# A change to a kernel

A Trainium2 kernel in Tile for eight cores. Each change is traced through the code before it is run; then its result is given, and at the end why.

## The inputs

From the reference program:

~~~python
D_MODEL = 1024
BATCH = 1
SEQ = 1024
DEPTH = 1
A_HEADS = 4
A_HEAD_DIM = 64
A_WIDTH = A_HEADS * A_HEAD_DIM
IDX_HEADS = 4
IDX_DIM = 64
TOPK_MAX = 256
B_GROUPS = 4
B_WIDTH = 256
B_GROUP_DIM = B_WIDTH // B_GROUPS
CHUNK = 128
C_HEADS = 4
C_HEAD_DIM = 32
C_V_DIM = 2 * C_HEAD_DIM
C_WIDTH = C_HEADS * C_V_DIM
N_BRANCH = 3
D_FF = 4 * D_MODEL
Q_BLOCK = 128
EPS = 1e-6
NEG = -1e30
IN_SIZES = (
    A_WIDTH, A_WIDTH, A_WIDTH,
    IDX_HEADS * IDX_DIM, IDX_DIM, IDX_HEADS,
    2 * B_WIDTH,
    C_HEADS * 2 * C_HEAD_DIM,
    C_HEADS * 2 * C_HEAD_DIM,
    C_WIDTH,
    N_BRANCH * D_MODEL,
)
N_IN = sum(IN_SIZES)
kernel_name = "hybrid_dsa_gmlp_diffattn_gated"
_first_inputs = setup_float32
_narrow_inputs = setup_float32
~~~

The reference program's inputs, by name, type and shape, before any split over the cores:

~~~text
x: bfloat16 [1, 1024, 1024]
attn_norm_g: bfloat16 [1, 1024]
w_in: bfloat16 [1, 1024, 5444]
idx_k_norm_g: bfloat16 [1, 64]
idx_k_norm_b: bfloat16 [1, 64]
sgu_norm_g: bfloat16 [1, 256]
sgu_norm_b: bfloat16 [1, 256]
sgu_w_s: bfloat16 [1, 4, 128, 128]
sgu_b_s: bfloat16 [1, 4, 128]
diff_lambda: bfloat16 [1, 4, 32]
diff_subln_g: bfloat16 [1, 64]
w_branch_a: bfloat16 [1, 256, 1024]
w_branch_b: bfloat16 [1, 256, 1024]
w_branch_c: bfloat16 [1, 256, 1024]
w_out: bfloat16 [1, 1024, 1024]
mlp_norm_g: bfloat16 [1, 1024]
w_ff1: bfloat16 [1, 1024, 4096]
w_ff2: bfloat16 [1, 4096, 1024]
final_norm_g: bfloat16 [1024]
~~~

## The kernel

This version passes the check below.

~~~python
import numpy as np
import ml_dtypes
import concourse.bass as bass
import concourse.tile as tile
from concourse import mybir
from concourse.masks import make_identity
F32 = mybir.dt.float32
F16 = mybir.dt.float16
BF = mybir.dt.bfloat16
I16 = mybir.dt.int16
AF = mybir.ActivationFunctionType
OP = mybir.AluOpType
AX = mybir.AxisListType
ALL = [list(range(8))]
EPS = 1e-6
NEGV = -(2.0 ** 100)
UT, UK = 2.0 ** 60, 2.0 ** 80
def input_shard_spec():
    return {"x": (None, ("core_a", "core_b", "hbm"), None)}
def kernel(tc, ins, outs):
    nc = tc.nc
    V, A, G, PE, SY = nc.vector, nc.scalar, nc.gpsimd, nc.tensor, nc.sync
    pos = np.arange(1024)
    cap_t = np.where(pos[None, :] <= pos[:, None], 16256.0, -16256.0)
    cap_d = nc.inline_tensor(cap_t.astype(ml_dtypes.bfloat16), name="cap_tbl")
    p = np.arange(128)
    tri_t = np.concatenate([np.where(p[None, :] <= p[:, None], 0.0, NEGV), np.where(p[None, :] >= p[:, None], 0.0, NEGV)], axis=1)
    tri_d = nc.inline_tensor(tri_t.astype(ml_dtypes.bfloat16), name="tri_tbl")
    from contextlib import ExitStack
    es = ExitStack()
    cp = es.enter_context(tc.tile_pool(name="cp", bufs=1))
    wp = es.enter_context(tc.tile_pool(name="wp", bufs=10))
    sp = es.enter_context(tc.tile_pool(name="sp", bufs=3))
    st = es.enter_context(tc.tile_pool(name="st", bufs=4))
    ps = es.enter_context(tc.psum_pool(name="ps", bufs=2))
    def after(ld, target):
        tc.add_manual_dep(ld.ins, target.ins.name, mybir.DependencyInfo(mybir.DependencyClass.Sync, mybir.DependencyReason.DATA), reason="order of loads")
    w_in = ins["w_in"][0]
    loads = []
    def ld(dst, src):
        i = SY.dma_start(out=dst, in_=src)
        loads.append(i)
        return i
    def throttle(n):
        if len(loads) > n:
            after(loads[-1], loads[-1 - n])
    def wt():
        return wp.tile([128, 8, 512], BF, name="w", tag="w")
    def wcols(t, o, a, b):
        return ld(t[:, :, o:o + b - a], w_in[:, a:b].rearrange("(k p) n -> p k n", p=128))
    xt = cp.tile([128, 1024], BF, name="xt")
    ld(xt[:], ins["x"][0])
    g12 = cp.tile([16, 128], BF, name="g12")
    ld(g12[0:8, :], ins["attn_norm_g"][0].rearrange("(k p) -> k p", p=128))
    ld(g12[8:16, :], ins["mlp_norm_g"][0].rearrange("(k p) -> k p", p=128))
    w_idx = wt()
    wcols(w_idx, 0, 768, 1092)
    kgb = cp.tile([128, 2], BF, name="kgb")
    for i in range(2):
        ld(kgb[64 * i:64 * i + 64, 0:1], ins["idx_k_norm_g"].rearrange("a d -> d a"))
        ld(kgb[64 * i:64 * i + 64, 1:2], ins["idx_k_norm_b"].rearrange("a d -> d a"))
    w_qk = wt()
    wcols(w_qk, 0, 1604, 2116)
    w_cv = wt()
    wcols(w_cv, 0, 2116, 2372)
    pid = SY.partition_id()
    tri = cp.tile([128, 2, 128], BF, name="tri")
    ld(tri[:], tri_d[:].rearrange("p (a b) -> p a b", a=2))
    cap = cp.tile([128, 1024], BF, name="cap")
    ika = cp.tile([128, 8, 128], F16, name="ika")
    cr = cp.tile([128, 8, 128], F16, name="cr")
    yr = cp.tile([128, 8, 64], F16, name="yr")
    kva = cp.tile([128, 8, 520], F16, name="kva")
    es.enter_context(tc.manual_schedule(engines={mybir.EngineType.PE, mybir.EngineType.Activation, mybir.EngineType.DVE, mybir.EngineType.Pool}))
    ecc = ExitStack()
    cc = ecc.enter_context(tc.collective(replica_groups=ALL, shared_outs=[ika[:], cr[:], yr[:], kva[:]], sems=4))
    warm = cp.tile([128, 512], BF, name="warm")
    V.memset(warm[:], 0.5)
    kqT = cp.tile([34, 2, 8, 128], F16, name="kqT")
    G.memset(kqT[32:34, 1, :, :], 256.0)
    mpad = cp.tile([128, 8, 34], F16, name="mpad")
    G.memset(mpad[:], 0.0)
    zt = cp.tile([128, 128], BF, name="zt")
    G.memset(zt[:], 0.0)
    wa0 = st.tile([128, 1], F32, name="wa0")
    A.activation(wa0[:], warm[:, 0:1], AF.Square)
    mhalf = cp.tile([128, 4], F32, name="mhalf")
    G.memset(mhalf[:], -0.5)
    idb = cp.tile([128, 128], BF, name="idb")
    make_identity(nc, idb[:])
    idf = cp.tile([128, 128], F16, name="idf")
    make_identity(nc, idf[:])
    ones = cp.tile([128, 1024], BF, name="ones")
    vaug = cp.tile([128, 8, 65], F16, name="vaug")
    kvm = cp.tile([128, 520], F16, name="kvm")
    def warmup(n, tag="O"):
        pw = ps.tile([128, 512], F32, name="pw", tag=tag)
        for _ in range(n):
            PE.matmul(pw[:], warm[:, 0:128], warm[:], start=True, stop=True)
    warmup(6)
    def rstd_of(ss, n, mul):
        m = st.tile([128, n], F32, name="rs_m", tag=f"rs_m{n}")
        V.tensor_scalar(m[:], ss, mul, EPS, OP.mult, OP.add)
        r = st.tile([128, n], F32, name="rs_r", tag=f"rs_r{n}")
        G.tensor_tensor(r[:], m[:], mhalf[:, 0:n], OP.pow)
        return r
    def rstd_two(s):
        m = st.tile([128, 1], F32, name="rs_m", tag="rs_m1")
        V.tensor_scalar(m[:], s[:, 0:1], s[:, 1:2], EPS, OP.add, OP.add)
        r = st.tile([128, 1], F32, name="rs_r", tag="rs_r1")
        G.tensor_tensor(r[:], m[:], mhalf[:, 0:1], OP.pow)
        return r
    def transpose4(src, ident, dt):
        t = ps.tile([128, 4, 128], dt, name="tp", tag="T")
        for k in range(4):
            PE.transpose(t[:, k, :], src[:, k * 128:(k + 1) * 128], ident[:])
        return t
    def bcast(ap, shape):
        return ap.to_broadcast(shape)
    j1 = sp.tile([128, 1024], BF, name="j1", tag="junk", bufs=1)
    s1 = st.tile([128, 2], F32, name="s1")
    A.activation(j1[:, 0:512], xt[:, 0:512], AF.Square, scale=1.0 / 32, accum_out=s1[:, 0:1])
    V.scalar_tensor_tensor(j1[:, 512:1024], xt[:, 512:1024], 1.0 / 1024, xt[:, 512:1024], OP.mult, OP.mult, accum_out=s1[:, 1:2])
    r1 = rstd_two(s1)
    tg = ps.tile([128, 16], BF, name="tg", tag="T")
    PE.transpose(tg[:], g12[:], idb[0:16, 0:16])
    gT = cp.tile([128, 16], F32, name="gT")
    A.copy(gT[:], tg[:])
    warmup(3)
    xh = cp.tile([128, 1024], F16, name="xh")
    V.tensor_scalar(xh[:], xt[:], r1[:], None, OP.mult)
    hT = cp.tile([128, 8, 128], F16, name="hT")
    th = [ps.tile([128, 5, 128], F16, name="th", tag="T") for _ in range(2)]
    for k in (5, 6, 7):
        PE.transpose(th[1][:, k - 5, :], xh[:, k * 128:(k + 1) * 128], idf[:])
    for k in range(5):
        PE.transpose(th[0][:, k, :], xh[:, k * 128:(k + 1) * 128], idf[:])
    for k in (5, 6, 7):
        A.activation(hT[:, k, :], th[1][:, k - 5, :], AF.Copy, scale=gT[:, k:k + 1])
    for a, b in ((0, 3), (3, 5)):
        V.tensor_tensor(hT[:, a:b, :], th[0][:, a:b, :], bcast(gT[:, a:b].unsqueeze(2), [128, b - a, 128]), OP.mult)
    pik = ps.tile([128, 512], F32, name="pik", tag="O")
    for k in range(8):
        PE.matmul(pik[:, 0:68], hT[:, k, :], w_idx[:, k, 256:324], start=(k == 0), stop=(k == 7))
    bst = st.tile([128, 6], F32, name="bst")
    V.bn_stats(bst[:], pik[:, 0:64])
    mv = st.tile([128, 2], F32, name="mv")
    V.bn_aggr(mv[:], bst[:])
    rk = rstd_of(mv[:, 1:2], 1, 1.0)
    piq = ps.tile([128, 512], F32, name="piq", tag="O")
    for c in range(2):
        for k in range(8):
            PE.matmul(piq[:, c * 128:c * 128 + 128], w_idx[:, k, c * 128:c * 128 + 128], hT[:, k, :], start=(k == 0), stop=(k == 7))
    qiT = cp.tile([128, 2, 128], F16, name="qiT")
    A.activation(qiT[:].rearrange("p c t -> p (c t)"), piq[:, 0:256], AF.Copy, scale=2.0 ** -6)
    kn = sp.tile([128, 2, 64], F16, name="kn", bufs=1)
    V.tensor_scalar(kn[:], bcast(pik[:, 0:64].unsqueeze(1), [128, 2, 64]), mv[:, 0:1], rk[:], OP.subtract, OP.mult)
    tk = ps.tile([128, 128], F16, name="tk", tag="T")
    PE.transpose(tk[:], kn[:].rearrange("p a d -> p (a d)"), idf[:])
    pc = ps.tile([128, 512], F32, name="pc", tag="O")
    for k in range(8):
        PE.matmul(pc[:], hT[:, k, :], w_qk[:, k, :], start=(k == 0), stop=(k == 7))
    ikm = cp.tile([128, 128], F16, name="ikm")
    i_ikm = V.tensor_scalar(ikm[:], tk[:], kgb[:, 0:1], kgb[:, 1:2], OP.mult, OP.add)
    inc = cc.remote_dma_broadcast_einops(ika[:], ikm[:], remote_sem=cc.sems[0], repeat="R p f -> S p R f")
    cc.wait_inc(cc.sems[0], inc, acquire=[ika[:]])
    wi = cp.tile([128, 4], F32, name="wi")
    V.tensor_copy(wi[:], pik[:, 64:68])
    wa_ = st.tile([128, 1], F32, name="wa_")
    V.tensor_reduce(wa_[:], wi[:], AX.X, OP.max, apply_absolute_value=True)
    V.tensor_scalar(wa_[:], wa_[:], 1e-30, None, OP.max)
    wr_ = st.tile([128, 1], F32, name="wr_")
    V.reciprocal(wr_[:], wa_[:])
    V.tensor_scalar(wi[:], wi[:], wr_[:], None, OP.mult)
    dw = cp.tile([128, 4, 128], F16, name="dw")
    for h in range(4):
        i_dw = V.tensor_scalar(dw[:, h, :], idf[:], wi[:, h:h + 1], None, OP.mult)
    pcv = ps.tile([128, 512], F32, name="pcv", tag="T")
    for k in range(8):
        PE.matmul(pcv[:, 0:256], hT[:, k, :], w_cv[:, k, 0:256], start=(k == 0), stop=(k == 7))
    cs = cp.tile([128, 8, 128], F16, name="cs")
    A.copy(cs[:, :, 0:32], pc[:, 0:256].rearrange("p (m d) -> p m d", m=8))
    A.copy(cs[:, :, 32:64], pc[:, 256:512].rearrange("p (m d) -> p m d", m=8))
    for c in range(2):
        i_cs = A.copy(cs[:, c:8:2, 64:128], pcv[:, 0:256].rearrange("p (m d) -> p m d", m=4))
    inc = cc.remote_dma_broadcast_einops(cr[:], cs[:], remote_sem=cc.sems[1], rearrange="R P S F -> S P R F")
    cc.wait_inc(cc.sems[1], inc, acquire=[cr[:]])
    after(ld(cap[:], cap_d[bass.ds(pid * 128, 128), :]), i_ikm)
    vgb = cp.tile([128, 2, 256], BF, name="vgb")
    ld(vgb[:, 0, :], ins["sgu_norm_g"][0].partition_broadcast(128))
    ld(vgb[:, 1, :], ins["sgu_norm_b"][0].partition_broadcast(128))
    bs4 = cp.tile([4, 128], BF, name="bs4")
    ld(bs4[:], ins["sgu_b_s"][0])
    wsg = cp.tile([128, 4, 128], BF, name="wsg")
    ld(wsg[:], ins["sgu_w_s"][0].rearrange("g t s -> t g s"))
    dl = cp.tile([128, 4, 32], BF, name="dl")
    ld(dl[:], ins["diff_lambda"][0].partition_broadcast(128))
    slg = cp.tile([128, 1], BF, name="slg")
    for i in range(2):
        ld(slg[i * 64:(i + 1) * 64, :], ins["diff_subln_g"].rearrange("a d -> d a"))
    w_uv = wt()
    after(ld(w_uv[:, 0:4, :], w_in[0:512, 1092:1604].rearrange("(k p) n -> p k n", p=128)), i_dw)
    uv2 = ld(w_uv[:, 4:8, :], w_in[512:1024, 1092:1604].rearrange("(k p) n -> p k n", p=128))
    w_aq = wt()
    aq_ = wcols(w_aq, 0, 0, 512)
    w_av = wt()
    wcols(w_av, 0, 512, 768)
    throttle(2)
    big = []
    def big_ld(dst, src):
        k = dst.shape[1] // 2
        for i in range(2):
            big.append(ld(dst[:, i * k:i * k + k], src[:, i * k:i * k + k]))
            if len(big) > 3:
                after(big[-1], big[-4])
    def ld_br(nm):
        t = wt()
        v = t[:, 0:4, :].rearrange("p (k n) c -> p k (n c)", k=2)
        big_ld(v, ins[nm][0].rearrange("(k p) n -> p k n", p=128))
        w_br.append(v)
    w_g = []
    w_br = []
    for i in (1, 2, 0):
        if i == 0:
            ld_br("w_branch_b")
        for n in range(2):
            t = wt()
            a = 2372 + 1024 * i + 512 * n
            big_ld(t[:], w_in[:, a:a + 512].rearrange("(k p) n -> p k n", p=128))
            w_g.append(t)
    ld_br("w_branch_c")
    ld_br("w_branch_a")
    w_o = []
    for i in range(2):
        t = wt()
        big_ld(t[:], ins["w_out"][0][:, 512 * i:512 * (i + 1)].rearrange("(k p) n -> p k n", p=128))
        w_o.append(t)
    w1 = []
    for i in range(8):
        t = wt()
        big_ld(t[:], ins["w_ff1"][0][:, 512 * i:512 * (i + 1)].rearrange("(k p) n -> p k n", p=128))
        w1.append(t)
    fg = cp.tile([128, 1024], BF, name="fg")
    after(ld(fg[:], ins["final_norm_g"][:].partition_broadcast(128)), big[-2])
    w2 = []
    for i in range(8):
        t = wt()
        n, q = i // 4, i % 4
        big_ld(t[:], ins["w_ff2"][0][1024 * q:1024 * (q + 1), 512 * n:512 * n + 512].rearrange("(k p) n -> p k n", p=128))
        w2.append(t)
    am2_ = st.tile([128, 2], F32, name="am2_")
    def dots(dst, h, n):
        b0 = 64 * (h % 2)
        PE.matmul(dst, qiT[b0:b0 + 64, h // 2, :], ika[b0:b0 + 64, 4 * n:4 * n + 4, :].rearrange("p r t -> p (r t)"), start=True, stop=True)
    rl = [[sp.tile([128, 2, 512], F16, name="rl", bufs=4) for _ in range(2)] for _ in range(2)]
    def wsum(n):
        psc = ps.tile([128, 512], F32, name="psc", tag="O")
        for h in range(4):
            PE.matmul(psc[:], dw[:, h, :], rl[n][h // 2][:, h % 2, :], start=(h == 0), stop=(h == 3))
        return psc
    pd = [ps.tile([128, 2, 512], F32, name="pd", tag="S") for _ in range(2)]
    for hp in range(2):
        for j in range(2):
            dots(pd[hp][:, j, :], 2 * hp + j, 0)
    pdt = [ps.tile([128, 512], F32, name="pdt", tag="T") for _ in range(2)]
    for j in range(2):
        dots(pdt[j][:], j, 1)
    i_r = A.activation(rl[0][0][:], pd[0][:], AF.Relu)
    after(uv2, i_r)
    after(aq_, i_r)
    V.tensor_scalar(rl[0][1][:], pd[1][:], 0.0, None, OP.max)
    pd3 = ps.tile([128, 2, 512], F32, name="pd", tag="S")
    for j in range(2):
        dots(pd3[:, j, :], 2 + j, 1)
    for j in range(2):
        A.activation(rl[1][0][:, j, :], pdt[j][:], AF.Relu)
    sc0 = wsum(0)
    V.tensor_scalar(rl[1][1][:], pd3[:], 0.0, None, OP.max)
    V.tensor_reduce(am2_[:, 0:1], sc0[:], AX.X, OP.max, apply_absolute_value=True)
    sc1 = wsum(1)
    V.tensor_reduce(am2_[:, 1:2], sc1[:], AX.X, OP.max, apply_absolute_value=True)
    tq = ps.tile([64, 8, 128], F16, name="tq", tag="T")
    for r in range(8):
        PE.transpose(tq[:, r, :], cr[:, r, 0:64], idf[:])
    warmup(4, "T")
    for a in range(0, 8, 4):
        for c in range(2):
            A.copy(kqT[0:32, c, a:a + 4, :], tq[32 * c:32 * c + 32, a:a + 4, :])
    qcT, kcT = kqT[0:32, 0, :, :], kqT[0:32, 1, :, :]
    am = st.tile([128, 1], F32, name="am")
    V.tensor_scalar(am[:], am2_[:, 0:1], am2_[:, 1:2], 1e-30, OP.max, OP.max)
    V.tensor_scalar(am[:], am[:], 1.0 / 16000, None, OP.mult)
    ar = st.tile([128, 1], F32, name="ar")
    V.reciprocal(ar[:], am[:])
    key = cp.tile([128, 1024], I16, name="key")
    for n, sc in ((0, sc0), (1, sc1)):
        V.scalar_tensor_tensor(key[:, 512 * n:512 * n + 512], sc[:], ar[:], cap[:, 512 * n:512 * n + 512], OP.mult, OP.min)
    G.memset(vaug[:, :, 64:65], 1.0)
    G.memset(kvm[:, 256:520], 1.0)
    G.tensor_copy(vaug[:, :, 0:64], cr[:, :, 64:128])
    G.memset(ones[:], 1.0)
    mxc = cp.tile([128, 8], F32, name="mxc")
    Sx = {}
    def c_s(i):
        S = Sx[i] = ps.tile([128, 1024], F32, name="Sc", tag="S")
        for c in range(i // 4 + 1):
            hi = min(4 * c + 4, i + 1)
            diag = hi == i + 1
            PE.matmul(S[:, 512 * c:128 * hi], qcT[:, i, :], kcT[:, 4 * c:hi, :].rearrange("p a b -> p (a b)"), start=True, stop=not diag)
            if diag:
                PE.matmul(S[:, 128 * i:128 * i + 128], idb[:], tri[:, 0, :], start=False, stop=True)
    def c_max(i):
        V.tensor_reduce(mxc[:, i:i + 1], Sx[i][:, 0:128 * (i + 1)], AX.X, OP.max)
    uv = sp.tile([128, 512], F32, name="uv", bufs=1)
    wsT = cp.tile([128, 4, 128], BF, name="wsT")
    bs = cp.tile([128, 4], F32, name="bs")
    pu_ = []
    def b0():
        pu_.append(ps.tile([128, 512], F32, name="puv", tag="O"))
        for k in range(4):
            PE.matmul(pu_[0][:], hT[:, k, :], w_uv[:, k, :], start=(k == 0), stop=False)
    def b1():
        puv = pu_[0]
        for k in range(4, 8):
            PE.matmul(puv[:], hT[:, k, :], w_uv[:, k, :], start=False, stop=(k == 7))
        tw = ps.tile([128, 5, 128], BF, name="tw", tag="T")
        for g in range(4):
            PE.transpose(tw[:, g, :], wsg[:, g, :], idb[:])
        PE.transpose(tw[:, 4, 0:4], bs4[:], idb[0:4, 0:4])
        A.activation(uv[:], puv[:], AF.Gelu_apprx_tanh)
        A.copy(wsT[:], tw[:, 0:4, :])
        A.copy(bs[:], tw[:, 4, 0:4])
        G.affine_select(out=wsT[:], in_=wsT[:], compare_op=OP.is_ge, fill=0.0, base=0, pattern=[[0, 4], [1, 128]], channel_multiplier=-1)
    bst2 = st.tile([128, 6], F32, name="bst2")
    mv2 = st.tile([128, 2], F32, name="mv2")
    rv = st.tile([128, 1], F32, name="rv")
    vt = sp.tile([128, 256], F32, name="vt", bufs=1)
    vnb = sp.tile([128, 256], BF, name="vnb", bufs=1)
    yb = sp.tile([128, 256], BF, name="yb", bufs=1)
    def b3():
        G.tensor_scalar(rv[:], mv2[:, 1:2], EPS, None, OP.add)
        G.tensor_tensor(rv[:], rv[:], mhalf[:, 0:1], OP.pow)
        G.tensor_scalar(vt[:], uv[:, 256:512], mv2[:, 0:1], rv[:], OP.subtract, OP.mult)
        G.tensor_tensor(vt[:], vt[:], vgb[:, 0, :], OP.mult)
        G.tensor_tensor(vnb[:], vt[:], vgb[:, 1, :], OP.add)
    def b4():
        psg = ps.tile([128, 512], F32, name="psg", tag="O")
        for g in range(4):
            PE.matmul(psg[:, g * 64:g * 64 + 64], wsT[:, g, :], vnb[:, g * 64:g * 64 + 64], start=(g == 0), stop=(g == 3))
        for g in range(4):
            A.activation(vt[:, g * 64:g * 64 + 64], psg[:, g * 64:g * 64 + 64], AF.Identity, bias=bs[:, g:g + 1])
        G.tensor_tensor(yb[:], vt[:], uv[:, 0:256], OP.mult)
    def mnc0():
        V.tensor_scalar(mpad[:, :, 32:33], mxc[:].unsqueeze(2), -1.0 / 256, None, OP.mult)
    def mnc1():
        V.scalar_tensor_tensor(mpad[:, :, 33:34], mxc[:].unsqueeze(2), -1.0 / 256, mpad[:, :, 32:33], OP.mult, OP.subtract)
    def c_row():
        for a in range(0, 8, 4):
            tm = ps.tile([128, 4, 128], F32, name="tm", tag="T")
            for i in range(a, a + 4):
                PE.matmul(tm[0:34, i - a, :], mpad[:, i, :], idf[:], start=True, stop=True)
            A.copy(kqT[32:34, 0, a:a + 4, :], tm[32:34, :, :])
    ys = cp.tile([128, 8, 64], F16, name="ys")
    po_ = {}
    def c_st(i):
        S = ps.tile([128, 8, 128], F32, name="ScT", tag="S")
        for j in range(i + 1):
            PE.matmul(S[:, j, :], kqT[:, 1, j, :], kqT[:, 0, i, :], start=True, stop=(j != i))
        PE.matmul(S[:, i, :], idb[:], tri[:, 1, :], start=False, stop=True)
        pT = sp.tile([128, 8, 128], F16, name="pT", bufs=3)
        A.activation(pT[:, 0:i + 1, :], S[:, 0:i + 1, :], AF.Exp, scale=32 ** -0.5)
        return pT
    def c_pv(i, pT):
        if i % 4 == 0:
            po_[i // 4] = ps.tile([128, 4, 65], F32, name="poc", tag="T")
        for j in range(i + 1):
            PE.matmul(po_[i // 4][:, i % 4, :], pT[:, j, :], vaug[:, j, :], start=(j == 0), stop=(j == i))
    def c_norm(g):
        rc4 = st.tile([128, 4, 1], F32, name="rc4")
        V.reciprocal(rc4[:], po_[g][:, :, 64:65])
        V.tensor_tensor(ys[:, 4 * g:4 * g + 4, :], po_[g][:, :, 0:64], bcast(rc4[:], [128, 4, 64]), OP.mult)
    incs = {}
    def c_back():
        incs["y"] = cc.remote_dma_broadcast_einops(yr[:], ys[:], remote_sem=cc.sems[2], rearrange="R P S F -> S P R F")
    def c_back_wait():
        cc.wait_inc(cc.sems[2], incs["y"], acquire=[yr[:]])
    qT = cp.tile([128, 256], F16, name="qT")
    pk_ = []
    def a_k(cs_):
        if not pk_:
            pk_.append(ps.tile([128, 512], F32, name="pk", tag="O"))
        for c in cs_:
            for k in range(8):
                PE.matmul(pk_[0][:, c * 128:c * 128 + 128], w_aq[:, k, c * 128:c * 128 + 128], hT[:, k, :], start=(k == 0), stop=(k == 7))
    def a_v():
        pv = ps.tile([128, 512], F32, name="pv", tag="O")
        for k in range(8):
            PE.matmul(pv[:, 0:256], hT[:, k, :], w_av[:, k, 0:256], start=(k == 0), stop=(k == 7))
        A.copy(kvm[:, 0:256], pk_[0][:, 256:512])
        A.copy(kvm[:, 256:516].rearrange("p (h d) -> p h d", h=4)[:, :, 0:64], pv[:, 0:256].rearrange("p (h d) -> p h d", h=4))
        A.copy(qT[:], pk_[0][:, 0:256])
        incs["a"] = cc.remote_dma_broadcast_einops(kva[:], kvm[:], remote_sem=cc.sems[3], repeat="R p f -> S p R f")
    nlam = cp.tile([128, 1], F32, name="nlam")
    slf = cp.tile([128, 1], F32, name="slf")
    le = st.tile([128, 2], F32, name="le")
    ls = st.tile([128, 2], F32, name="ls")
    lt_ = st.tile([128, 2, 32], F32, name="lt_", bufs=1)
    def lam0():
        V.tensor_tensor(lt_[:], dl[:, 0:4:2, :], dl[:, 1:4:2, :], OP.mult)
    def lam1():
        V.tensor_reduce(ls[:], lt_[:], AX.X, OP.add)
    def lam_exp():
        A.activation(le[:], ls[:], AF.Exp)
    def lam2():
        V.tensor_scalar(nlam[:], le[:, 1:2], le[:, 0:1], -0.2, OP.subtract, OP.add)
    yc = cp.tile([128, 4, 64], F32, name="yc")
    ycn = sp.tile([128, 4, 64], F16, name="ycn", bufs=1)
    def yc1():
        G.tensor_scalar(slf[:], slg[:], 0.8, None, OP.mult)
        G.tensor_scalar(yc[:], yr[:, 1:8:2, :], nlam[:], None, OP.mult)
        G.tensor_tensor(yc[:], yc[:], yr[:, 0:8:2, :], OP.add)
    yss = st.tile([128, 4], F32, name="yss")
    def yc2():
        ysq = sp.tile([128, 4, 64], F32, name="ysq", bufs=1)
        for h in range(4):
            A.activation(ysq[:, h, :], yc[:, h, :], AF.Square, scale=0.125, accum_out=yss[:, h:h + 1])
    def yc3():
        ry = st.tile([128, 4], F32, name="ry")
        G.tensor_scalar(ry[:], yss[:], EPS, None, OP.add)
        G.tensor_tensor(ry[:], ry[:], mhalf[:], OP.pow)
        G.tensor_tensor(ycn[:], yc[:], bcast(ry[:].unsqueeze(2), [128, 4, 64]), OP.mult)
    gt = cp.tile([128, 3, 1024], F16, name="gt")
    pg_ = {}
    def gate(i, n, ks=range(8)):
        if ks[0] == 0:
            pg_[0] = ps.tile([128, 512], F32, name="pg", tag="O")
        pg = pg_[0]
        for k in ks:
            PE.matmul(pg[:], hT[:, k, :], w_g[2 * i + n][:, k, :], start=(k == 0), stop=(k == 7))
        if ks[-1] == 7:
            A.activation(gt[:, i, n * 512:n * 512 + 512], pg[:], AF.Tanh, scale=0.5)
    pbs_, mgs = {}, {}
    yT_ = {}
    def branch_t(j, tag):
        y, dt, idn = ((yb[:], BF, idb), (ycn[:].rearrange("p h d -> p (h d)"), F16, idf))[j]
        ty = ps.tile([128, 2, 128], dt, name="ty", tag=tag)
        for k in range(2):
            PE.transpose(ty[:, k, :], y[:, k * 128:k * 128 + 128], idn[:])
        yT = yT_[j] = sp.tile([128, 2, 128], dt, name=f"yT{j}", bufs=1)
        if j == 1:
            A.activation(yT[:], ty[:], AF.Copy, scale=slf[:])
        else:
            A.copy(yT[:], ty[:])
        pbs_[j] = sp.tile([128, 1024], F16, name="pbs", bufs=2)
    def branch_m(j, n):
        sl = slice(n * 512, n * 512 + 512)
        pb = ps.tile([128, 512], F32, name="pb", tag="O")
        for k in range(2):
            PE.matmul(pb[:], yT_[j][:, k, :], w_br[j][:, k, sl], start=(k == 0), stop=(k == 1))
        A.copy(pbs_[j][:, sl], pb[:])
    def branch(j):
        branch_t(j, "O")
        branch_m(j, 0)
        branch_m(j, 1)
    def tmul(j):
        t = mgs[j] = sp.tile([128, 1024], F16, name="mg", bufs=2)
        G.tensor_tensor(t[:], gt[:, j, :], pbs_[j][:], OP.mult)
    cand = cp.tile([128, 1], F32, name="cand")
    V.memset(cand[:], 0.0)
    cmp = sp.tile([128, 1024], BF, name="cmp", tag="junk", bufs=1)
    def bisect(b, f1=None, f2=None):
        cnt = st.tile([128, 1], F32, name="cnt")
        V.tensor_scalar(cmp[:], key[:], cand[:], 0.0, OP.is_ge, OP.add, accum_out=cnt[:])
        if f1 is not None:
            f1()
        d = st.tile([128, 1], F32, name="d")
        if b > 0:
            V.tensor_scalar(d[:], cnt[:], 255.5, 0.5, OP.is_ge, OP.subtract)
        else:
            V.tensor_scalar(d[:], cnt[:], 255.5, 1.0, OP.is_ge, OP.subtract)
        if f2 is not None:
            f2()
        if b > 0:
            V.scalar_tensor_tensor(cand[:], d[:], float(2 ** b), cand[:], OP.mult, OP.add)
        else:
            V.tensor_tensor(cand[:], d[:], cand[:], OP.add)
    pts = {}
    def cstep(i):
        pts[i] = c_st(i)
        if i > 0:
            c_pv(i - 1, pts[i - 1])
    def cm(i):
        return lambda: c_max(i)
    def seq(*fs):
        def f():
            for g in fs:
                g()
        return f
    lo, hi = range(4), range(4, 8)
    c_s(0)
    c_s(1)
    b0()
    bisect(14, seq(cm(0), lam0), seq(cm(1), lam1))
    c_s(2)
    c_s(3)
    b1()
    lam_exp()
    bisect(13, cm(2), cm(3))
    c_s(4)
    c_s(5)
    a_k((2, 3))
    bisect(12, cm(4), cm(5))
    c_s(6)
    c_s(7)
    a_k((0, 1))
    a_v()
    bisect(11, cm(6), cm(7))
    warmup(2)
    bisect(10, mnc0, mnc1)
    c_row()
    bisect(9, lambda: V.bn_stats(bst2[:], uv[:, 256:512]), lambda: V.bn_aggr(mv2[:], bst2[:]))
    b3()
    cstep(0)
    gate(0, 0, lo)
    cstep(1)
    bisect(8, lam2, None)
    cstep(2)
    gate(0, 0, hi)
    bisect(7)
    cstep(3)
    bisect(6)
    cstep(4)
    b4()
    warmup(1)
    bisect(5)
    cstep(5)
    gate(0, 1, lo)
    bisect(4, lambda: c_norm(0))
    cstep(6)
    bisect(3)
    cstep(7)
    gate(0, 1, hi)
    c_pv(7, pts[7])
    branch(0)
    bisect(2)
    bisect(1)
    c_norm(1)
    c_back()
    c_back_wait()
    cc.wait_inc(cc.sems[3], incs["a"], acquire=[kva[:]])
    ecc.close()
    bisect(0)
    V.tensor_scalar(cand[:], cand[:], -16100.0, None, OP.max)
    nbias = st.tile([128, 1], F32, name="nbias")
    V.tensor_scalar(nbias[:], cand[:], -1.0, -0.5, OP.mult, OP.add)
    eqn = cp.tile([128, 1024], BF, name="eqn")
    V.tensor_scalar(eqn[:], key[:], cand[:], -UT, OP.is_equal, OP.mult)
    cbig = st.tile([128, 1], F32, name="cbig")
    V.tensor_scalar(cbig[:], cand[:], -UK, None, OP.mult)
    sg = st.tile([128, 1], F32, name="sg")
    sgj = sp.tile([128, 1024], BF, name="sgj", tag="junk", bufs=1)
    A.activation(sgj[:], key[:], AF.Sign, bias=nbias[:], accum_out=sg[:])
    kd = cp.tile([128, 1024], BF, name="kd")
    A.activation(kd[:], key[:], AF.Identity, bias=cbig[:], scale=UK)
    cum = sp.tile([128, 1024], F32, name="cum", tag="sm", bufs=2)
    V.tensor_tensor_scan(cum[:], ones[:], eqn[:], 0.0, OP.mult, OP.add)
    needn = st.tile([128, 1], F32, name="needn")
    V.tensor_scalar(needn[:], sg[:], 0.5 * UT, 255.5 * UT, OP.mult, OP.add)
    ex = cp.tile([128, 1024], BF, name="ex")
    V.scalar_tensor_tensor(ex[:], cum[:], needn[:], kd[:], OP.subtract, OP.add)
    V.tensor_scalar(ex[:], ex[:], 0.0, None, OP.min)
    def a_s(h):
        ch, b0 = h // 2, 64 * (h % 2)
        S = ps.tile([128, 1024], F32, name="Sa", tag="S")
        for n in range(2):
            PE.matmul(S[:, n * 512:n * 512 + 512], qT[b0:b0 + 64, ch * 128:ch * 128 + 128], kva[b0:b0 + 64, 4 * n:4 * n + 4, ch * 128:ch * 128 + 128], start=True, stop=True)
        return S
    gate(1, 0)
    Ss = [a_s(0), a_s(1)]
    yc1()
    yc2()
    gate(1, 1)
    yc3()
    tmul(0)
    gate(2, 0)
    def a_max(h):
        sm = sp.tile([128, 1024], F32, name="sm", tag="sm", bufs=2)
        mn = st.tile([128, 1], F32, name="mn")
        V.tensor_tensor_reduce(sm[:], Ss[h][:], ex[:], -0.125, 3.0e38, OP.add, OP.min, mn[:])
        pa = sp.tile([128, 1024], F16, name="pa", tag="rl", bufs=4)
        A.activation(pa[:], sm[:], AF.Exp, bias=mn[:], scale=-1.0)
        return pa
    def a_t(pa, engs):
        pT = sp.tile([128, 8, 128], F16, name="pT", bufs=3)
        for i in range(2):
            t = transpose4(pa[:, 512 * i:512 * i + 512], idf, F16)
            if engs[i] is A:
                A.copy(pT[:, 4 * i:4 * i + 4, :], t[:])
            else:
                V.tensor_copy(pT[:, 4 * i:4 * i + 4, :], t[:])
        return pT
    def a_pv(h, pT):
        for j in range(8):
            PE.matmul(oa[:, h, :], pT[:, j, :], kva[:, j, 256 + 65 * h:256 + 65 * h + 65], start=(j == 0), stop=(j == 7))
    pas = [a_max(0), a_max(1)]
    Ss.append(a_s(2))
    branch_t(1, "T")
    pas.append(a_max(2))
    oa = ps.tile([128, 4, 65], F32, name="oa", tag="O")
    pT0 = a_t(pas[0], (A, V))
    Ss.append(a_s(3))
    pas.append(a_max(3))
    branch_m(1, 0)
    a_pv(0, pT0)
    pT1 = a_t(pas[1], (A, V))
    branch_m(1, 1)
    tmul(1)
    a_pv(1, pT1)
    pT2 = a_t(pas[2], (V, V))
    a_pv(2, pT2)
    pT3 = a_t(pas[3], (A, V))
    t2 = [ps.tile([128, 512], F32, name="tmg", tag="S") for _ in range(2)]
    for n in range(2):
        PE.matmul(t2[n][:], zt[:], warm[:], start=True, stop=False)
        for src in (pbs_[0], pbs_[1], mgs[0]):
            for j in range(4):
                q = slice((4 * n + j) * 128, (4 * n + j) * 128 + 128)
                PE.matmul(t2[n][:, j * 128:j * 128 + 128], src[:, q], idf[:], start=False, stop=False)
    a_pv(3, pT3)
    gate(2, 1, lo)
    ra = st.tile([128, 4, 1], F32, name="ra")
    V.reciprocal(ra[:], oa[:, :, 64:65])
    ya = sp.tile([128, 4, 64], F16, name="ya", bufs=1)
    V.tensor_tensor(ya[:], oa[:, :, 0:64], bcast(ra[:], [128, 4, 64]), OP.mult)
    ty = ps.tile([128, 2, 128], F16, name="ty", tag="T")
    for k in range(2):
        PE.transpose(ty[:, k, :], ya[:].rearrange("p h d -> p (h d)")[:, k * 128:k * 128 + 128], idf[:])
    gate(2, 1, hi)
    yaT = sp.tile([128, 2, 128], F16, name="yaT", bufs=1)
    V.tensor_copy(yaT[:], ty[:])
    mT = cp.tile([128, 8, 128], BF, name="mT")
    mga = sp.tile([128, 1024], BF, name="mga", bufs=1)
    pbs2 = []
    for n in range(2):
        pb = ps.tile([128, 512], F32, name="pb", tag="T")
        for k in range(2):
            PE.matmul(pb[:], yaT[:, k, :], w_br[2][:, k, n * 512:n * 512 + 512], start=(k == 0), stop=(k == 1))
        pbs2.append(pb)
    for n in range(2):
        for j in range(4):
            q = slice((4 * n + j) * 128, (4 * n + j) * 128 + 128)
            PE.matmul(t2[n][:, j * 128:j * 128 + 128], mgs[1][:, q], idf[:], start=False, stop=False)
    for n in range(2):
        sl = slice(n * 512, n * 512 + 512)
        V.scalar_tensor_tensor(mga[:, sl], gt[:, 2, sl], 1.0, pbs2[n][:], OP.add, OP.mult)
        for j in range(4):
            q = slice((4 * n + j) * 128, (4 * n + j) * 128 + 128)
            PE.matmul(t2[n][:, j * 128:j * 128 + 128], mga[:, q], idb[:], start=False, stop=(j == 3))
        A.copy(mT[:, 4 * n:4 * n + 4, :], t2[n][:].rearrange("p (a b) -> p a b", a=4))
    x1b = sp.tile([128, 1024], BF, name="x1b", tag="junk", bufs=1)
    x1 = cp.tile([128, 1024], F32, name="x1")
    h2T = cp.tile([128, 8, 128], BF, name="h2T")
    po = [ps.tile([128, 512], F32, name="po", tag="O") for _ in range(2)]
    def w_out(n, ks):
        for k in ks:
            PE.matmul(po[n][:], mT[:, k, :], w_o[n][:, k, :], start=(k == 0), stop=(k == 7))
    def x1_of(n):
        sl = slice(n * 512, n * 512 + 512)
        V.scalar_tensor_tensor(x1b[:, sl], po[n][:], 0.5, xt[:, sl], OP.mult, OP.add)
    def h2_of(n):
        t = [ps.tile([128, 2, 128], BF, name="tp", tag="T") for _ in range(2)]
        for k in (2, 3, 0, 1):
            PE.transpose(t[k // 2][:, k % 2, :], x1b[:, (4 * n + k) * 128:(4 * n + k + 1) * 128], idb[:])
        for k in range(2, 4):
            A.activation(h2T[:, 4 * n + k, :], t[1][:, k - 2, :], AF.Copy, scale=gT[:, 8 + 4 * n + k:9 + 4 * n + k])
        V.tensor_tensor(h2T[:, 4 * n:4 * n + 2, :], t[0][:], bcast(gT[:, 8 + 4 * n:10 + 4 * n].unsqueeze(2), [128, 2, 128]), OP.mult)
    pf0 = ps.tile([128, 4, 128], F32, name="pf", tag="S")
    def ff1_first(ks):
        for k in ks:
            for j in range(4):
                PE.matmul(pf0[:, j, :], w1[0][:, k, j * 128:j * 128 + 128], h2T[:, k, :], start=False, stop=(k == 7 and j == 3))
    w_out(0, range(8))
    x1_of(0)
    w_out(1, lo)
    h2_of(0)
    w_out(1, hi)
    x1_of(1)
    PE.matmul(pf0[:].rearrange("p a b -> p (a b)"), zt[:], warm[:], start=True, stop=False)
    ff1_first(lo)
    h2_of(1)
    ff1_first(hi)
    aT = cp.tile([128, 32, 128], BF, name="aT")
    s2 = st.tile([128, 2], F32, name="s2")
    rq = st.tile([128, 1], F32, name="rq")
    def norm2():
        j2 = sp.tile([128, 1024], BF, name="j2", tag="mg", bufs=2)
        for n in range(2):
            sl = slice(n * 512, n * 512 + 512)
            V.scalar_tensor_tensor(x1[:, sl], po[n][:], 0.5, xt[:, sl], OP.mult, OP.add)
            A.activation(j2[:, sl], x1[:, sl], AF.Square, scale=1.0 / 32, accum_out=s2[:, n:n + 1])
        ss2 = st.tile([128, 1], F32, name="ss2")
        V.tensor_scalar(ss2[:], s2[:, 0:1], s2[:, 1:2], EPS, OP.add, OP.add)
        V.reciprocal(rq[:], ss2[:])
    for f in range(8):
        pf = pf0 if f == 0 else ps.tile([128, 4, 128], F32, name="pf", tag="S")
        for j in range(4) if f else ():
            for k in range(8):
                PE.matmul(pf[:, j, :], w1[f][:, k, j * 128:j * 128 + 128], h2T[:, k, :], start=(k == 0), stop=(k == 7))
        rr = sp.tile([128, 4, 128], BF, name="rr", bufs=2)
        A.activation(rr[:], pf[:], AF.Relu)
        V.tensor_tensor(aT[:, 4 * f:4 * f + 4, :], rr[:], rr[:], OP.mult)
        if f == 1:
            norm2()
    pieces = ((0, 512), (512, 768), (768, 1024))
    x2 = sp.tile([128, 1024], F32, name="x2", tag="sm", bufs=2)
    s3 = st.tile([128, 3], F32, name="s3")
    j3 = sp.tile([128, 1024], BF, name="j3", tag="junk", bufs=1)
    ob = cp.tile([128, 1024], BF, name="ob")
    r8 = cp.tile([128, 8], F32, name="r8")
    ogs = [wt(), wt()]
    dsts = [ogs[0][:], ogs[1][:, :, 0:256], ogs[1][:, :, 256:512]]
    ecc = ExitStack()
    cc = ecc.enter_context(tc.collective(replica_groups=ALL, shared_outs=[o[:] for o in ogs] + [r8[:]], sems=4))
    incs = []
    for c, (a, b) in enumerate(pieces):
        n = a // 512
        py = ps.tile([128, 512], F32, name="py", tag="O")
        for q in range(32):
            PE.matmul(py[:, 0:b - a], aT[:, q, :], w2[4 * n + q // 8][:, q % 8, a - 512 * n:b - 512 * n], start=(q == 0), stop=(q == 31))
        V.scalar_tensor_tensor(x2[:, a:b], py[:, 0:b - a], rq[:], x1[:, a:b], OP.mult, OP.add)
        A.activation(j3[:, a:b], x2[:, a:b], AF.Square, scale=1.0 / 32, accum_out=s3[:, c:c + 1])
        V.tensor_tensor(ob[:, a:b], x2[:, a:b], fg[:, a:b], OP.mult)
        incs.append(cc.remote_dma_broadcast_einops(dsts[c], ob[:, a:b], remote_sem=cc.sems[c], repeat="R p f -> S p R f"))
        if c == 1:
            s3a = st.tile([128, 1], F32, name="s3a")
            V.tensor_scalar(s3a[:], s3[:, 0:1], s3[:, 1:2], EPS, OP.add, OP.add)
    r3 = st.tile([128, 1], F32, name="r3")
    m3 = st.tile([128, 1], F32, name="m3")
    V.tensor_tensor(m3[:], s3a[:], s3[:, 2:3], OP.add)
    G.tensor_tensor(r3[:], m3[:], mhalf[:, 0:1], OP.pow)
    incs.append(cc.remote_dma_broadcast_einops(r8[:].unsqueeze(2), r3[:], remote_sem=cc.sems[3], repeat="R p f -> S p R f"))
    for c in range(3):
        cc.wait_inc(cc.sems[c], incs[c], acquire=[dsts[c]])
    cc.wait_inc(cc.sems[3], incs[3], acquire=[r8[:]])
    ecc.close()
    of = [wt(), wt()]
    ov = [o[:].rearrange("p (r h) c -> p r (h c)", r=4) for o in of]
    out_r = outs[0][0].rearrange("(r p) f -> p r f", p=128)
    for r in range(8):
        for n in range(2):
            o = ov[r // 4][:, r % 4, 512 * n:512 * n + 512]
            if r in (3, 6):
                A.activation(o, ogs[n][:, r, :], AF.Copy, scale=r8[:, r:r + 1])
            else:
                V.tensor_scalar(o, ogs[n][:, r, :], r8[:, r:r + 1], None, OP.mult)
        SY.dma_start(out=out_r[:, r, :], in_=ov[r // 4][:, r % 4, :])
    es.close()
~~~

## The check

Each version is built for the chip and then run in the instruction-level simulator with its race detector on. The run must end, and the outputs must be finite and agree with the reference within bounds. A version can fail by a data race, a semaphore race, a deadlock, NaN or inf, wrong values, a read of memory that it has not written, or a refusal by the build. The simulator fills memory that was never written with NaN and refuses most reads of bytes that still belong to an earlier tile. Tile gives a tile its slot at its first write; tiles of one tag take their slots in the order in which the code first writes them, while other ready work may be reordered; a deadlock over slots is found when the kernel is built.

## Change 1, to the kernel above

~~~diff
--- before.py
+++ after.py
@@ -71,9 +71,12 @@
     cr = cp.tile([128, 8, 128], F16, name="cr")
     yr = cp.tile([128, 8, 64], F16, name="yr")
     kva = cp.tile([128, 8, 520], F16, name="kva")
+    hTa = [wp.tile([128, 8, 4, 128], F16, name="w", tag="w") for _ in range(2)]
+    gt = cp.tile([128, 8, 384], F16, name="gt")
+    gtf = gt[:].rearrange("p r c -> p (r c)")
     es.enter_context(tc.manual_schedule(engines={mybir.EngineType.PE, mybir.EngineType.Activation, mybir.EngineType.DVE, mybir.EngineType.Pool}))
     ecc = ExitStack()
-    cc = ecc.enter_context(tc.collective(replica_groups=ALL, shared_outs=[ika[:], cr[:], yr[:], kva[:]], sems=4))
+    cc = ecc.enter_context(tc.collective(replica_groups=ALL, shared_outs=[ika[:], cr[:], yr[:], kva[:], hTa[0][:], hTa[1][:], gt[:]], sems=7))
     warm = cp.tile([128, 512], BF, name="warm")
     V.memset(warm[:], 0.5)
     kqT = cp.tile([34, 2, 8, 128], F16, name="kqT")
@@ -206,6 +209,9 @@
     w_av = wt()
     wcols(w_av, 0, 512, 768)
     throttle(2)
+    w_gs = wt()
+    ld(w_gs[:, :, 0:384], w_in[:, bass.ds(pid * 384 + 2372, 384)].rearrange("(k p) n -> p k n", p=128))
+    throttle(2)
     big = []
     def big_ld(dst, src):
         k = dst.shape[1] // 2
@@ -218,16 +224,8 @@
         v = t[:, 0:4, :].rearrange("p (k n) c -> p k (n c)", k=2)
         big_ld(v, ins[nm][0].rearrange("(k p) n -> p k n", p=128))
         w_br.append(v)
-    w_g = []
     w_br = []
-    for i in (1, 2, 0):
-        if i == 0:
-            ld_br("w_branch_b")
-        for n in range(2):
-            t = wt()
-            a = 2372 + 1024 * i + 512 * n
-            big_ld(t[:], w_in[:, a:a + 512].rearrange("(k p) n -> p k n", p=128))
-            w_g.append(t)
+    ld_br("w_branch_b")
     ld_br("w_branch_c")
     ld_br("w_branch_a")
     w_o = []
@@ -296,6 +294,9 @@
     for n, sc in ((0, sc0), (1, sc1)):
         V.scalar_tensor_tensor(key[:, 512 * n:512 * n + 512], sc[:], ar[:], cap[:, 512 * n:512 * n + 512], OP.mult, OP.min)
     G.memset(vaug[:, :, 64:65], 1.0)
+    for i in range(2):
+        inc = cc.remote_dma_broadcast_einops(hTa[i][:].rearrange("p r a b -> p r (a b)"), hT[:, 4 * i:4 * i + 4, :].rearrange("p a b -> p (a b)"), remote_sem=cc.sems[4 + i], repeat="R p f -> S p R f")
+        cc.wait_inc(cc.sems[4 + i], inc, acquire=[hTa[i][:]])
     G.memset(kvm[:, 256:520], 1.0)
     G.tensor_copy(vaug[:, :, 0:64], cr[:, :, 64:128])
     G.memset(ones[:], 1.0)
@@ -429,16 +430,18 @@
         G.tensor_scalar(ry[:], yss[:], EPS, None, OP.add)
         G.tensor_tensor(ry[:], ry[:], mhalf[:], OP.pow)
         G.tensor_tensor(ycn[:], yc[:], bcast(ry[:].unsqueeze(2), [128, 4, 64]), OP.mult)
-    gt = cp.tile([128, 3, 1024], F16, name="gt")
+    gs = wp.tile([128, 8, 384], F16, name="w", tag="w")
     pg_ = {}
-    def gate(i, n, ks=range(8)):
+    def gate(r, ks=range(8)):
         if ks[0] == 0:
             pg_[0] = ps.tile([128, 512], F32, name="pg", tag="O")
-        pg = pg_[0]
         for k in ks:
-            PE.matmul(pg[:], hT[:, k, :], w_g[2 * i + n][:, k, :], start=(k == 0), stop=(k == 7))
+            PE.matmul(pg_[0][:, 0:384], hTa[k // 4][:, r, k % 4, :], w_gs[:, k, 0:384], start=(k == 0), stop=(k == 7))
         if ks[-1] == 7:
-            A.activation(gt[:, i, n * 512:n * 512 + 512], pg[:], AF.Tanh, scale=0.5)
+            A.activation(gs[:, r, :], pg_[0][:, 0:384], AF.Tanh, scale=0.5)
+    def gates_back():
+        incs["g"] = cc.remote_dma_broadcast_einops(gt[:], gs[:], remote_sem=cc.sems[6], rearrange="R P S F -> S P R F")
+        cc.wait_inc(cc.sems[6], incs["g"], acquire=[gt[:]])
     pbs_, mgs = {}, {}
     yT_ = {}
     def branch_t(j, tag):
@@ -464,7 +467,7 @@
         branch_m(j, 1)
     def tmul(j):
         t = mgs[j] = sp.tile([128, 1024], F16, name="mg", bufs=2)
-        G.tensor_tensor(t[:], gt[:, j, :], pbs_[j][:], OP.mult)
+        G.tensor_tensor(t[:], gtf[:, 1024 * (j + 1):1024 * (j + 2)], pbs_[j][:], OP.mult)
     cand = cp.tile([128, 1], F32, name="cand")
     V.memset(cand[:], 0.0)
     cmp = sp.tile([128, 1024], BF, name="cmp", tag="junk", bufs=1)
@@ -521,11 +524,11 @@
     bisect(9, lambda: V.bn_stats(bst2[:], uv[:, 256:512]), lambda: V.bn_aggr(mv2[:], bst2[:]))
     b3()
     cstep(0)
-    gate(0, 0, lo)
+    gate(0, lo)
     cstep(1)
     bisect(8, lam2, None)
     cstep(2)
-    gate(0, 0, hi)
+    gate(0, hi)
     bisect(7)
     cstep(3)
     bisect(6)
@@ -534,22 +537,20 @@
     warmup(1)
     bisect(5)
     cstep(5)
-    gate(0, 1, lo)
+    gate(1, lo)
     bisect(4, lambda: c_norm(0))
     cstep(6)
     bisect(3)
     cstep(7)
-    gate(0, 1, hi)
+    gate(1, hi)
     c_pv(7, pts[7])
     branch(0)
     bisect(2)
     bisect(1)
-    c_norm(1)
+    bisect(0, lambda: c_norm(1))
     c_back()
     c_back_wait()
     cc.wait_inc(cc.sems[3], incs["a"], acquire=[kva[:]])
-    ecc.close()
-    bisect(0)
     V.tensor_scalar(cand[:], cand[:], -16100.0, None, OP.max)
     nbias = st.tile([128, 1], F32, name="nbias")
     V.tensor_scalar(nbias[:], cand[:], -1.0, -0.5, OP.mult, OP.add)
@@ -575,14 +576,13 @@
         for n in range(2):
             PE.matmul(S[:, n * 512:n * 512 + 512], qT[b0:b0 + 64, ch * 128:ch * 128 + 128], kva[b0:b0 + 64, 4 * n:4 * n + 4, ch * 128:ch * 128 + 128], start=True, stop=True)
         return S
-    gate(1, 0)
+    gate(2)
+    gate(3)
     Ss = [a_s(0), a_s(1)]
     yc1()
+    gate(4)
     yc2()
-    gate(1, 1)
     yc3()
-    tmul(0)
-    gate(2, 0)
     def a_max(h):
         sm = sp.tile([128, 1024], F32, name="sm", tag="sm", bufs=2)
         mn = st.tile([128, 1], F32, name="mn")
@@ -602,32 +602,38 @@
     def a_pv(h, pT):
         for j in range(8):
             PE.matmul(oa[:, h, :], pT[:, j, :], kva[:, j, 256 + 65 * h:256 + 65 * h + 65], start=(j == 0), stop=(j == 7))
+    gate(5)
     pas = [a_max(0), a_max(1)]
+    gate(6)
     Ss.append(a_s(2))
     branch_t(1, "T")
     pas.append(a_max(2))
+    gate(7)
+    gates_back()
+    ecc.close()
+    tmul(0)
     oa = ps.tile([128, 4, 65], F32, name="oa", tag="O")
     pT0 = a_t(pas[0], (A, V))
     Ss.append(a_s(3))
     pas.append(a_max(3))
-    branch_m(1, 0)
     a_pv(0, pT0)
     pT1 = a_t(pas[1], (A, V))
+    a_pv(1, pT1)
+    branch_m(1, 0)
+    pT2 = a_t(pas[2], (V, V))
     branch_m(1, 1)
     tmul(1)
-    a_pv(1, pT1)
-    pT2 = a_t(pas[2], (V, V))
     a_pv(2, pT2)
     pT3 = a_t(pas[3], (A, V))
     t2 = [ps.tile([128, 512], F32, name="tmg", tag="S") for _ in range(2)]
     for n in range(2):
         PE.matmul(t2[n][:], zt[:], warm[:], start=True, stop=False)
-        for src in (pbs_[0], pbs_[1], mgs[0]):
+        for src in (pbs_[0], pbs_[1]):
             for j in range(4):
                 q = slice((4 * n + j) * 128, (4 * n + j) * 128 + 128)
                 PE.matmul(t2[n][:, j * 128:j * 128 + 128], src[:, q], idf[:], start=False, stop=False)
     a_pv(3, pT3)
-    gate(2, 1, lo)
+    warmup(4)
     ra = st.tile([128, 4, 1], F32, name="ra")
     V.reciprocal(ra[:], oa[:, :, 64:65])
     ya = sp.tile([128, 4, 64], F16, name="ya", bufs=1)
@@ -635,7 +641,7 @@
     ty = ps.tile([128, 2, 128], F16, name="ty", tag="T")
     for k in range(2):
         PE.transpose(ty[:, k, :], ya[:].rearrange("p h d -> p (h d)")[:, k * 128:k * 128 + 128], idf[:])
-    gate(2, 1, hi)
+    warmup(1)
     yaT = sp.tile([128, 2, 128], F16, name="yaT", bufs=1)
     V.tensor_copy(yaT[:], ty[:])
     mT = cp.tile([128, 8, 128], BF, name="mT")
@@ -647,12 +653,13 @@
             PE.matmul(pb[:], yaT[:, k, :], w_br[2][:, k, n * 512:n * 512 + 512], start=(k == 0), stop=(k == 1))
         pbs2.append(pb)
     for n in range(2):
-        for j in range(4):
-            q = slice((4 * n + j) * 128, (4 * n + j) * 128 + 128)
-            PE.matmul(t2[n][:, j * 128:j * 128 + 128], mgs[1][:, q], idf[:], start=False, stop=False)
+        for src in (mgs[0], mgs[1]):
+            for j in range(4):
+                q = slice((4 * n + j) * 128, (4 * n + j) * 128 + 128)
+                PE.matmul(t2[n][:, j * 128:j * 128 + 128], src[:, q], idf[:], start=False, stop=False)
     for n in range(2):
         sl = slice(n * 512, n * 512 + 512)
-        V.scalar_tensor_tensor(mga[:, sl], gt[:, 2, sl], 1.0, pbs2[n][:], OP.add, OP.mult)
+        V.scalar_tensor_tensor(mga[:, sl], gtf[:, sl], 1.0, pbs2[n][:], OP.add, OP.mult)
         for j in range(4):
             q = slice((4 * n + j) * 128, (4 * n + j) * 128 + 128)
             PE.matmul(t2[n][:, j * 128:j * 128 + 128], mga[:, q], idb[:], start=False, stop=(j == 3))
~~~

### Trace

1. The hunks in order.
- Setup: two `hTa` tiles [128,8,4,128] F16 in pool `wp`, tag "w"; `gt` becomes [128,8,384] F16 with flat view `gtf`; the first collective gets three more shared outputs and `sems=7`.
- Loads: `w_gs` takes one "w" tile, filled from columns `pid * 384 + 2372`, plus a second `throttle(2)`.
- The six `w_g` loads go; `ld_br("w_branch_b")` stays, now first in the big list.
- Two broadcasts of `hT` halves into `hTa`, sems 4 and 5, each followed by a `wait_inc`.
- `gate(r, ks)` multiplies `hTa` by `w_gs` and writes `gs`, a tile of tag "w"; `gates_back` sends `gs` to `gt` on sem 6.
- `tmul` and `mga` read `gtf`.
- Gate calls are re-placed; `bisect(0)` moves before `c_back`; `ecc.close()` moves after `gates_back`.
- `branch_m`, `a_pv`, `tmul` and the `mgs` accumulations are reordered; `warmup` calls fill in.

2. Sizes. `hTa[i]` is 8·4·128·2 = 8192 B per partition; a `wt()` tile is 8·512·2 = 8192 B. `gs` is 8·384·2 = 6144 B and fits the slot. `gt` was 3·1024·2 = 6144 B and is now 8·384·2 = 6144 B. The pool keeps ten slots of 8192 B, so the space total does not grow.

3. Gate indexing. Core c holds columns 384c to 384c+383 of the 3072 gate columns. `gate(r)` uses the transposed activations of core r: row block k = 0 reads `hTa[0][:, r, 0, :]`, k = 4 reads `hTa[1][:, r, 0, :]`, k = 7 reads `hTa[1][:, r, 3, :]`. The output is [128, 384] F32, 1536 B, inside one 2 KiB bank. `rearrange="R P S F -> S P R F"` has the form used for `cr` and `yr`: slice S of the sender goes to core S at row R of the destination. So `gtf` column 384R + c is global column 384R + c. Branch a is 0:1024, j = 0 is 1024:2048, j = 1 is 2048:3072. These match the old `i = 0, 1, 2` order in `w_in`, so the values would be right.

4. Semaphores. Index 6 is below `sems=7`, and 4, 5, 6 are each used once with one `wait_inc`. Old indices 0 to 3 are unchanged. Inside this collective no wait shares a semaphore with another broadcast.

5. PSUM order. `gate(0, lo)` holds an "O" bank while `cstep` uses "S" and "T"; `gate(0, hi)` closes it before `b4` takes its "O" bank. `gate(1, lo)` to `gate(1, hi)` has no other "O" writer between. `gate(7)` ends before `oa` is first written; later `branch_m` and `warmup` use the other "O" buffer. `t2` opens with zero matmuls over the whole bank with `start=True` and accumulates with `start=False`, and the last `mga` matmul comes after both `mgs` sources. The sum is complete.

6. Question: in what order are the tiles of tag "w" first written, and do ten slots serve that order? The loads all stand in the code before the first call of `gate`. Listing first writes:
- `w_idx`, `w_qk`, `w_cv`: 3.
- `w_uv`, `w_aq`, `w_av`, `w_gs`: 4, total 7.
- `w_branch_b`, `w_branch_c`, `w_branch_a`: 3, total 10.
- `w_o`: 2, total 12; `w1`: 8, total 20; `w2`: 8, total 28.
- `hTa`: 2. Either the collective entry counts as the write (then they are fourth and fifth), or the broadcasts after `key` do (then they follow `w2[7]`). The builder's treatment is not printed, so both readings are carried.
- `gs`: its first write is `A.activation(gs[:, r, :], ...)` in `gate(0, hi)`, which the code reaches long after the loop filling `w2`.

7. First reading: `hTa` early. `gs` is the 31st tile of the tag, so at least 21 of the 30 before it must be released before it has a slot, and `w2[7]` must already have its own. Releases possible without any write of `gs`: `w_idx`, `w_qk`, `w_cv`, `w_uv`, `w_aq`, `w_av`. That is 6. `w_gs` and both `hTa` are read by `gate(7)`, whose PE matmuls reuse two "O" banks drained by the activations into `gs`, so they are not released. Even granting all three branch weights, the count is 9, well below 21.

8. What stands on the other side. The tenth tile is `w_branch_b`; after six releases `w_branch_c`, `w_branch_a`, `w_o[0]`, `w_o[1]`, `w1[0]` and `w1[1]` can load. `w1[2]` needs another release. `w1[0]` is released only after `ff1_first(hi)`, which needs `h2T`, then `x1b`, `po`, `mT`, `mga`, and `mga` reads `gtf`. `gt` is filled by `gates_back` from `gs`. So `w1[2]` to `w2[7]` wait for releases that need `gs`, and `gs` waits for its turn behind `w2[7]`.

9. Could the scheduler put `gs` ahead? Other ready work may be reordered, but first writes within a tag keep code order, so `gs` cannot pass `w1[2]`. The `tile()` call position of `gs` does not help either, since the slot comes at the first write, and that call too stands after the loads. The manual schedule on PE and Activation also pins `gate(0, hi)` before everything leading to `h2T`.

10. Second reading: `hTa` first written at its broadcasts. Then `hTa[0]` itself stands behind `w2[7]`, and `gate(0, lo)` needs it. The cycle is the same, met one tile earlier.

11. Was this cycle in the old code? Its only "w" tiles outside the loads were `ogs` and `of`, first written after the `ff1` and `ff2` code, and `gt` lived in `cp`. Every earlier "w" tile could be consumed without them. The cycle comes from placing `gs` in `wp`.

12. Remaining places. `bisect(0, lambda: c_norm(1))` still ends before `cand` is clamped. `ecc.close()` follows `gates_back`, so sem 6 is used inside its collective. `tmul(0)` follows the wait that acquires `gt`. None fails ahead of the slot cycle.

13. Weighing: the slot cycle holds under both readings of `hTa` and on every schedule that keeps first-write order within the tag. It should be found when the kernel is built, before any value is computed. The forecast is a deadlock over the slots of tag "w", with `gs` waiting behind the `w1` and `w2` loads that need `gs` themselves.

Verdict before the run: it deadlocks (chance of passing: 4 in 100).

### Result

The version deadlocked.

~~~text
concourse.bass_interp.DeadlockException: Deadlock detected!
Tile w_333 (needed by I-334, InstDMACopy from kernel.py::41) is waiting for a slot of tag 'w' (without tag= or offset=, a tile's tag is its name) of pool 'wp' (bufs=10); all of that tag's slots are held by w_134, w_135, w_310, w_312, w_315, w_318, w_321, w_324, w_327, w_330.
If the tiles on a line above must be live at the same time, raise bufs= for their tag or give some of them another tag.
Core 0, ins I-337, InstDMACopy from kernel.py::41 deadlocked waiting for instruction I-334, InstDMACopy from kernel.py::41 to start in instruction I-337
Core 0, ins I-338, InstDMACopy from kernel.py::41 deadlocked waiting for instruction I-334, InstDMACopy from kernel.py::41 to complete in instruction I-338
Core 0, ins I-346, InstDMACopy from kernel.py::41 deadlocked waiting for instruction I-343, InstDMACopy from kernels/tile_own_58
~~~

## Trying a fix

Steps 6 to 8 found it. `w_134` and `w_135` fit `hTa`, `w_310` fits `w_gs`; the next seven are three branch weights, two `w_o`, `w1[0]` and `w1[1]`. `w_333` is `w1[2]`. `gs` can take a slot outside this tag: `aT` has 8192 B, enough for its 6144, and is written later.

~~~diff
--- before.py
+++ after.py
@@ -431,5 +431,5 @@
         G.tensor_tensor(ry[:], ry[:], mhalf[:], OP.pow)
         G.tensor_tensor(ycn[:], yc[:], bcast(ry[:].unsqueeze(2), [128, 4, 64]), OP.mult)
-    gs = wp.tile([128, 8, 384], F16, name="w", tag="w")
+    gs = cp.tile([128, 8, 384], F16, name="gs", tag="aT")
     pg_ = {}
     def gate(r, ks=range(8)):
~~~

With `gs` outside tag "w", `gate` and `gates_back` need none of the waiting loads, so `hTa` and `w_gs` can be released and `w1[2]` gets a slot. The space total stays, because `gs` shares the single slot that `aT` takes by its name. New risk: the first write of `aT` must wait for the send that reads `gs`; nothing before that send needs `aT`. A race that the deadlock hid remains possible, but passing is likelier. Chance of passing: 82 in 100.

The patched version passed the check.

The patched version passes, so the build finds a slot order and no hidden race shows; it was not run on a chip. The patch cures the fault: `gs` stays, only its place changes, and the space total does not grow. It gives up independence between `aT` and `gs`: the first write of `aT` now waits for the send that reads `gs`.

## Why change 1 failed

The rule that decides the case is in the setup: a tile takes its slot at its first write, and tiles of one tag are first written in code order. The manual schedule adds to it by keeping the branch code behind `gate(0, hi)`. Before the change the gate results went into `gt` in pool `cp`, so no gate needed a slot behind the weights.

On a chip. The build stops while the instructions are being ordered, so no program exists and nothing reaches a chip.

The trace in hindsight. Step 6 and steps 7 to 9 decided it; step 8's "`w1[2]` needs another release" agrees with the try's reading of the message.
Step 10 is false in "met one tile earlier": `hTa[0]` would be the 29th tile against the 31st for `gs`, two earlier.
Step 11 is false in "first written after the `ff1` and `ff2` code": the collective that shares `ogs` is entered before the pieces loop, and the first broadcast into `dsts[0]` is inside that loop, before the second and third ff2 pieces; both stand after all weight loads.
The open doubt of step 6 is settled in favour of early slots. Under the second reading `hTa[0]` would still stand behind `w2[7]` with `gs` moved away, and the patched version would deadlock too, but it passed. `w_134` and `w_135` in the message fit this.

To carry over. When a new tile joins a shared tag, list the first writes in code order, and check that neither the new tile nor any tile queued ahead of it needs a release which depends on the new tile.
